# A change to a kernel

A Trainium2 kernel in Tile for eight cores. Each change is traced through the code before it is run; then its result is given, and at the end why.

## The inputs

From the reference program:

~~~python
D_MODEL = 1024
BATCH = 1
SEQ = 512
DEPTH = 1
D_A = 1024
CONV_A = 3
D_B = 1024
CONV_B = 31
D_C = 1024
N_HEADS_C = 8
HEAD_C = D_C // N_HEADS_C
CHUNK = 128
N_BRANCH = 3
SPLITS = (D_A, 2 * D_A, 3 * D_A, 3 * D_A + D_B, 3 * D_A + 2 * D_B, 3 * D_A + 2 * D_B + 2 * D_C)
D_IN = 3 * D_A + 2 * D_B + 2 * D_C + N_BRANCH * D_MODEL
N_GROUPS_MOE = 4
EXPERTS_PER_GROUP = 8
N_EXPERTS = N_GROUPS_MOE * EXPERTS_PER_GROUP
TOP_K = 2
D_FF_EXPERT = 512
MOE_BLOCK = 128
RMS_EPS = 1e-6
LN_EPS = 1e-5
kernel_name = "hybrid_conv_gmlp_hmoe_encoder"
_drawn_inputs = setup_float32
def setup_float32(seed: int = 0) -> dict:
    key = jax.random.key(0)
    ks = jax.random.split(key, 26)
    def nrm(k, shape, scale):
        return jax.random.normal(k, shape, jnp.float32) * scale
    def gain(k, shape):
        return 1.0 + 0.02 * jax.random.normal(k, shape, jnp.float32)
    L, D = DEPTH, D_MODEL
    return {
        "x": nrm(ks[0], (BATCH, SEQ, D), 1.0),
        "norm_mix": gain(ks[1], (L, D)),
        "w_in": nrm(ks[2], (L, D, D_IN), D ** -0.5),
        "conv_a": nrm(ks[3], (L, CONV_A, D_A), CONV_A ** -0.5),
        "w_a_out": nrm(ks[4], (L, D_A, D), D_A ** -0.5),
        "conv_b": nrm(ks[5], (L, CONV_B, D_B), CONV_B ** -0.5),
        "ln_b_g": gain(ks[6], (L, D_B)),
        "ln_b_b": nrm(ks[7], (L, D_B), 0.02),
        "w_b_out": nrm(ks[8], (L, D_B, D), D_B ** -0.5),
        "ln_c_g": gain(ks[9], (L, D_C)),
        "ln_c_b": nrm(ks[10], (L, D_C), 0.02),
        "w_s": nrm(ks[11], (L, N_HEADS_C, CHUNK, CHUNK), CHUNK ** -0.5),
        "b_s": gain(ks[12], (L, N_HEADS_C, CHUNK)),
        "w_c_out": nrm(ks[13], (L, D_C, D), D_C ** -0.5),
        "w_o": nrm(ks[14], (L, D, D), D ** -0.5),
        "norm_ffn": gain(ks[15], (L, D)),
        "w_group": nrm(ks[16], (L, D, N_GROUPS_MOE), D ** -0.5),
        "b_group": nrm(ks[17], (L, N_GROUPS_MOE), 0.01),
        "w_router": nrm(ks[18], (L, D, N_EXPERTS), D ** -0.5),
        "b_router": nrm(ks[19], (L, N_EXPERTS), 0.01),
        "w1": nrm(ks[20], (L, N_EXPERTS, D, D_FF_EXPERT), D ** -0.5),
        "w3": nrm(ks[21], (L, N_EXPERTS, D, D_FF_EXPERT), D ** -0.5),
        "w2": nrm(ks[22], (L, N_EXPERTS, D_FF_EXPERT, D), D_FF_EXPERT ** -0.5),
        "norm_final": gain(ks[23], (D,)),
    }
def setup_float32(seed=0):
    import zlib
    import numpy as np
    out = dict(_drawn_inputs(seed))
    spreads = {}
    factors = {'ln_b_g': 14.351,
     'ln_b_b': 16.005,
     'ln_c_g': 17.052,
     'ln_c_b': 17.515,
     'b_s': 16.673,
     'b_group': 23.65,
     'b_router': 19.996,
     'norm_final': 8.436,
     'norm_ffn': 4.401}
    for name, (base, spread) in spreads.items():
        noise = np.random.default_rng([zlib.crc32(name.encode()), seed]).standard_normal(out[name].shape)
        drawn = base * np.exp(spread * noise) if base else spread * noise
        out[name] = __import__('jax').numpy.asarray(drawn.astype(out[name].dtype))
    for name, factor in factors.items():
        out[name] = (out[name] * factor).astype(out[name].dtype)
    return out
def setup_inputs():
    return {k: jnp.asarray(v).astype(jnp.bfloat16) for k, v in setup_float32(0).items()}
~~~

## The kernel

This version passes the check below. Parts that the changes do not touch are left out, as marked.

~~~python
import concourse.bass as bass
import concourse.tile as tile
from concourse import mybir
DT = mybir.dt
F32, F32R, BF16, F16, U32, I32 = DT.float32, DT.float32r, DT.bfloat16, DT.float16, DT.uint32, DT.int32
AF = mybir.ActivationFunctionType
ALU = mybir.AluOpType
AX = mybir.AxisListType
PSUM = bass.MemoryType.PSUM
GROUPS = [list(range(8))]
D = 1024
T = 512
FF = 512
NCH = 4
CORES = ("core_a", "core_b", "hbm")
def input_shard_spec():
    return {
# ... lines 18 to 22 left out
        "w_o": (None, None, CORES),
# ... lines 24 to 32 left out
def kernel(tc, ins, outs):
# ... lines 34 to 36 left out
    def pool(**kw):
        p = tc.tile_pool(**kw)
        pools.append(p)
        return p.__enter__()
    const = pool(name="const", bufs=1)
    scr = pool(name="scr", bufs=1)
    ps = pool(name="ps", bufs=7, space=PSUM)
# ... lines 44 to 50 stand in the diff
        for i, n in enumerate(("w1", "w3", "w2")):
            OFS[f"{n}_{g}"] = 76 + 24 * g + 8 * i
    ORDER = ["val", "gate", "v", "u", "xa", "ca", "ba", "ga", "gc", "gb"]
    for i, n in enumerate(ORDER):
        OFS["w_" + n] = 55.5 + 4 * (i % 5)
# ... lines 56 to 62 stand in the diff
    ov = pool(name="ov", bufs=1)
    def big(shape, dtype, name):
        return ov.tile(shape, dtype, name=name, offset=int(OFS[name] * KB))
    def bank(shape, dtype=F32):
        return ps.tile(shape, dtype, tag="bank", name="bank")
    pid = nc.sync.partition_id()
    pid_v = nc.vector.partition_id()
    ctx = nc.allow_non_contiguous_dma(reason="weight column slices")
# ... lines 71 to 73 left out
    xt = big([128, NCH, D], BF16, "xt")
    xin = ins["x"][0].rearrange("(c p) d -> p c d", p=128)
    w_in = ins["w_in"][0].rearrange("(k p) n -> p k n", p=128)
    BL = dict(xa=0, ba=1, ca=2, val=3, gate=4, u=5, v=6, ga=7, gb=8, gc=9)
# ... lines 78 to 80 left out
    def load_w(nme):
        w = big([128, 8, 128], BF16, "raw_" + nme)
        nc.sync.dma_start(out=w[:], in_=w_in[:, :, bass.ds(pid * 128 + BL[nme] * 1024, 128)])
        wraw[nme] = w
    def conv_w(nme, eng=None):
        r = big([128, 8, 128], F32R, "w_" + nme)
        if eng is None:
            nc.gpsimd.tensor_copy(out=r[:], in_=wraw[nme][:])
        else:
            nc.scalar.activation(out=r[:], in_=wraw[nme][:], func=AF.Copy)
        wr[nme] = r
    g8 = const.tile([8, 128], BF16, name="g8")
    rows = const.tile([46, 128], BF16, name="rows")
    nc.sync.dma_start(out=g8[:], in_=ins["norm_mix"][0].rearrange("(k p) -> k p", p=128))
# ... lines 95 to 99 left out
    nc.sync.dma_start(out=rows[0:31, :], in_=ins["conv_b"][0])
# ... lines 101 to 104 left out
    identf = const.tile([128, 128], F32, name="identf")
    nc.gpsimd.memset(identf[:], 1.0)
    nc.gpsimd.affine_select(out=identf[:], in_=identf[:], pattern=[[-1, 128]], compare_op=ALU.is_equal,
                            fill=0.0, base=0, channel_multiplier=1)
    nhalf = const.tile([128, NCH], F32, name="nhalf")
    nc.vector.memset(nhalf[:], -0.5)
    warm = const.tile([128, 1], F32, name="warm")
    nc.scalar.activation(out=warm[:], in_=nhalf[:, 0:1], func=AF.Gelu_apprx_tanh)
    identb = const.tile([128, 128], BF16, name="identb")
    nc.vector.tensor_copy(out=identb[:], in_=identf[:])
    onesb = const.tile([128, 128], BF16, name="onesb")
    nc.gpsimd.memset(onesb[:], 1.0)
    onesf = big([128, 128], F32, "onesf")
    nc.gpsimd.memset(onesf[:], 1.0)
    ident2 = const.tile([128, 128], BF16, name="ident2")
    nc.vector.tensor_scalar_mul(out=ident2[:], in0=identf[:], scalar1=2.0)
    hident = big([128, 128], F32, "hident")
    nc.vector.tensor_scalar_mul(out=hident[:], in0=identf[:], scalar1=0.5)
    def inv_sqrt(dst, src):
        nc.gpsimd.tensor_tensor(out=dst, in0=src, in1=nhalf[:, 0:src.shape[1]], op=ALU.pow)
    for lo_, n, src in (
        (31, 3, ins["conv_a"][0]),
        (34, 1, ins["ln_c_g"][:, :]),
        (35, 1, ins["ln_c_b"][:, :]),
        (36, 1, ins["ln_b_g"][:, :]),
        (37, 1, ins["ln_b_b"][:, :]),
        (38, 8, ins["norm_ffn"][0].rearrange("(k p) -> k p", p=128)),
    ):
        nc.gpsimd.dma_start(out=rows[lo_:lo_ + n, :], in_=src)
    pfill = psf.tile([128, T], F32, name="pfill")
    ofill = big([128, T], BF16, "fill")
    nc.vector.memset(ofill[:], 1.0)
    def fill(n, src=None):
        src = ofill[:] if src is None else src
        for _ in range(n):
            nc.tensor.matmul(pfill[:, 0:src.shape[1]], lhsT=src[:, 0:128], rhs=src, start=True, stop=True)
    zp = wt([128, T + 32], F32R, "zp")
    nc.gpsimd.memset(zp[:, 0:16].bitcast(F32), 0.0)
    nc.gpsimd.memset(zp[:, 16 + T:].bitcast(F32), 0.0)
    AGP = "R p f -> S p R f"
    lc_sa = const.tile([128, 8, 2 * NCH], F32, name="lc_sa")
    lb_sa = const.tile([128, 8, 2 * NCH], F32, name="lb_sa")
    ZC = big([128, 8, T], F16, "ZC")
    ZA = big([128, 8, T], F16, "ZA")
    ZB = big([128, 8, T], F16, "ZB")
    MT = [big([128, 8, 256], F16, f"MT{h}") for h in range(2)]
    block = tc.collective(replica_groups=GROUPS, sems=7,
                          shared_outs=[t[:] for t in (lc_sa, lb_sa, ZC, ZA, ZB, *MT)])
    cc = block.__enter__()
    s0, sl, sc, sa_, sb, *sm_ = cc.sems
# ... lines 155 to 162 left out
    hT = big([128, 8, T], F32R, "hT")
# ... lines 164 to 195 left out
    xs = const.tile([128, NCH, 128], BF16, name="xs")
    def proj(nme, ks=range(8), p=None):
# ... lines 198 to 201 left out
    def allgather(dst, src, pat):
        with tc.collective(replica_groups=GROUPS, shared_outs=[dst], sems=1) as cc:
            (recv,) = cc.sems
            inc = cc.remote_dma_broadcast_einops(dst, src, remote_sem=recv, repeat=pat)
            cc.wait_inc(recv, inc, acquire=[dst])
    def ln_finish(sa, nme):
        sm = const.tile([128, 2 * NCH], F32, name=nme + "_sm")
        nc.vector.tensor_reduce(out=sm[:], in_=sa[:].rearrange("p r f -> p f r"), axis=AX.X, op=ALU.add)
        m2 = const.tile([128, NCH], F32, name=nme + "_m2")
        nc.vector.scalar_tensor_tensor(out=m2[:], in0=sm[:, 0:NCH], scalar=1.0 / D / D, in1=sm[:, 0:NCH],
                                       op0=ALU.mult, op1=ALU.mult)
        rstd = const.tile([128, NCH], F32, name=nme + "_rstd")
        nc.vector.scalar_tensor_tensor(out=rstd[:], in0=sm[:, NCH:], scalar=1.0 / D, in1=m2[:], op0=ALU.mult,
                                       op1=ALU.subtract)
        nc.vector.tensor_scalar(out=rstd[:], in0=rstd[:], scalar1=0.0, scalar2=1e-5, op0=ALU.max, op1=ALU.add)
        inv_sqrt(rstd[:], rstd[:])
        mv = const.tile([128, NCH], F32, name=nme + "_mv")
        nc.vector.tensor_scalar_mul(out=mv[:], in0=sm[:, 0:NCH], scalar1=1.0 / D)
        return mv, rstd
    def sumsq(dst, src):
        sq = scr.tile([128, 128], F32, name="sq", tag="sq")
        nc.vector.scalar_tensor_tensor(out=sq[:], in0=src, scalar=1.0, in1=src, op0=ALU.mult, op1=ALU.mult,
                                       accum_out=dst)
    diag = big([128, 31, 128], F32R, "diag")
    todo = list(range(31))
    def diags(n, eng):
        for _ in range(min(n, len(todo))):
            k = todo.pop(0)
            if eng is nc.vector:
                nc.vector.tensor_scalar_mul(out=diag[:, k, :], in0=hident[:], scalar1=cb[:, k:k + 1])
            else:
                nc.scalar.activation(out=diag[:, k, :], in_=hident[:], func=AF.Copy, scale=cb[:, k:k + 1])
    load_w("u")
    nc.sync.dma_start(out=wsb[:], in_=ins["w_s"][0, 0])
    nc.sync.dma_start(out=bs_row[:], in_=ins["b_s"][0])
    for nme in ("xa", "ca", "ba", "ga", "gc", "gb"):
        load_w(nme)
    conv_w("v")
    rsd = big([128, NCH, 128], F32, "rsd")
    nc.vector.tensor_mul(out=rsd[:], in0=identf[:].unsqueeze(1).to_broadcast((128, NCH, 128)),
                         in1=rs[:].unsqueeze(2).to_broadcast((128, NCH, 128)))
    nc.vector.tensor_copy(out=xs[:], in_=xt[:, :, bass.ds(pid_v * 128, 128)])
    p_rs = bank([128, T])
    nc.tensor.matmul(p_rs[:], lhsT=onesf[:], rhs=rsd[:].rearrange("p c f -> p (c f)"), start=True, stop=True)
    p = bank([128, 46], BF16)
    nc.tensor.transpose(p[:], rows[:], identb[0:46, 0:46])
# ... lines 248 to 252 left out
    RSB = wt([128, T], F32, "RSB")
    nc.scalar.activation(out=RSB[:], in_=p_rs[:], func=AF.Copy)
# ... lines 255 to 257 left out
    val = wt([128, T], F32, "val")
# ... lines 259 to 262 left out
    sg = wt([128, T], F32, "sg")
    nc.vector.tensor_mul(out=sg[:], in0=p[:], in1=RSB[:])
    nc.scalar.activation(out=sg[:], in_=sg[:], func=AF.Tanh, scale=0.5)
    diags(2, nc.vector)
    nc.vector.scalar_tensor_tensor(out=zp[:, 16:16 + T], in0=sg[:], scalar=1.0, in1=val[:], op0=ALU.add, op1=ALU.mult)
# ... lines 268 to 270 left out
    vraw = wt([128, T], F32, "vraw")
# ... lines 272 to 278 left out
    pz = bank([128, T])
    def taps(lo_, hi_):
        for k in range(lo_, hi_):
            nc.tensor.matmul(pz[:], lhsT=diag[:, k, :], rhs=zp[:, 1 + k:1 + k + T], start=k == 0, stop=k == 30)
    def to_tokens(dst, src, st):
        p = bank([128, NCH, 128])
        for c in range(NCH):
            nc.tensor.transpose(p[:, c, :], src[:, c * 128:(c + 1) * 128], identf[:])
        for c in range(NCH):
            nc.scalar.activation(out=dst[:, c, :], in_=p[:, c, :], func=AF.Copy, accum_out=st[:, c:c + 1])
            sumsq(st[:, NCH + c:NCH + c + 1], dst[:, c, :])
    taps(0, 8)
# ... lines 291 to 296 stand in the diff
        if after:
            nc.gpsimd.memset(t[:, 0, 0:1], 0.0)
        nc.sync.dma_start(out=t[:], in_=ins[nme][0].rearrange("(k p) n -> p k n", p=128))
        wo[nme] = t
    WX = {n: ins[n][0].rearrange("e (k p) f -> e p k f", p=128) for n in ("w1", "w3", "w2")}
    W1, W3, W2 = {}, {}, {}
    WD = dict(w1=W1, w3=W3, w2=W2)
    def load_expert(nme, g, after=False):
        shape = [128, 4, D] if nme == "w2" else [128, 8, FF]
        t = big(shape, BF16, f"{nme}_{g}")
        if after:
            nc.gpsimd.memset(t[:, 0, 0:1], 0.0)
        nc.sync.dma_start(out=t[:], in_=WX[nme][bass.ds(pid + 8 * g, 1)].rearrange("o p k f -> (o p) k f"))
        WD[nme][g] = t
    inc = cc.remote_dma_broadcast_einops(lc_sa[:], lc_st[:], remote_sem=s0, repeat=AGP)
    cc.wait_inc(s0, inc, acquire=[lc_sa[:]])
    pw = bank([128, 128], BF16)
    nc.tensor.transpose(pw[:], wsb[:], identb[:])
# ... lines 315 to 319 left out
    load_expert("w1", 0)
# ... lines 321 to 323 left out
    nc.sync.dma_start(out=wgr_b[:, 0:4], in_=ins["w_group"][0])
    nc.sync.dma_start(out=wgr_b[:, 4:36], in_=ins["w_router"][0])
    bias_b = const.tile([128, 36], BF16, name="bias_b")
    nc.sync.dma_start(out=bias_b[:, 0:4], in_=ins["b_group"][0].partition_broadcast(128))
    nc.sync.dma_start(out=bias_b[:, 4:36], in_=ins["b_router"][0].partition_broadcast(128))
    gfin_b = const.tile([128, 512], BF16, name="gfin_b")
    for h in range(2):
        nc.sync.dma_start(out=gfin_b[h * 64:(h + 1) * 64, :],
                          in_=ins["norm_final"][h * 512:(h + 1) * 512].partition_broadcast(64))
    load_expert("w3", 0)
    taps(8, 20)
    p2 = bank([128, 2, 128])
    nc.tensor.matmul(p2[:, 0, :], lhsT=onesb[:], rhs=wsTb[:], start=True, stop=True)
    nc.tensor.matmul(p2[:, 1, :], lhsT=onesb[0:1, :], rhs=bs_row[:], start=True, stop=True)
    rct = const.tile([128, 128], F32, name="rct")
    nc.scalar.activation(out=rct[:], in_=p2[:, 0, :], func=AF.Copy, scale=lcb)
    nc.vector.tensor_add(out=rct[:], in0=rct[:], in1=p2[:, 1, :])
    RSB2 = wt([128, T], F32, "RSB2")
# ... lines 342 to 346 left out
    tp = wt([128, T + 2], F32, "tp")
    nc.vector.memset(tp[:, 0:1], 0.0)
    nc.vector.memset(tp[:, T + 1:], 0.0)
    ya_in = wt([128, T], F16, "ya_in")
    yb_in = wt([128, T], F16, "yb_in")
    G = {}
    def gate(nme, p):
        t = wt([128, T], F32, "t_" + nme)
        nc.vector.tensor_mul(out=t[:], in0=p[:], in1=RSB[:])
        nc.scalar.activation(out=t[:], in_=t[:], func=AF.Tanh, scale=0.5)
        G[nme] = t
    zc = wt([128, T], F32, "zc")
    nc.scalar.activation(out=zc[:], in_=pz[:], func=AF.Copy)
    p_u = proj("u", range(0, 4))
    zt = wt([128, NCH, 128], F32, "zt")
    lb_st = const.tile([128, 2 * NCH], F32, name="lb_st")
    to_tokens(zt, zc, lb_st)
    proj("u", range(4, 8), p_u)
# ... lines 365 to 370 stand in the diff
    nc.scalar.activation(out=warm[:], in_=warm[:], func=AF.Exp)
    vn = wt([128, NCH, 128], F32R, "vn")
    for c in range(NCH):
        nc.vector.tensor_scalar(out=vn[:, c, :], in0=v[:, c, :], scalar1=vm[:, c:c + 1], scalar2=vr[:, c:c + 1],
                                op0=ALU.subtract, op1=ALU.mult)
    conv_w("gc")
    p_xa = proj("xa")
    pc = bank([128, NCH, 128])
    for c in range(NCH):
        nc.tensor.matmul(pc[:, c, :], lhsT=vn[:, c, :], rhs=wsT[:], start=True, stop=True)
    xa = wt([128, T], F32, "xa")
    nc.vector.tensor_mul(out=xa[:], in0=p_xa[:], in1=RSB2[:])
    p = proj("ca")
    cc.wait_inc(sl, inc_l, acquire=[lb_sa[:]])
    zm, zr = ln_finish(lb_sa, "lb")
    gt = wt([128, NCH, 128], F32, "gt")
    nc.vector.scalar_tensor_tensor(out=gt[:], in0=pc[:], scalar=lcg,
                                   in1=rct[:].unsqueeze(1).to_broadcast((128, NCH, 128)), op0=ALU.mult, op1=ALU.add)
# ... lines 389 to 394 stand in the diff
        nc.vector.tensor_scalar(out=zn[:, c, :], in0=zt[:, c, :], scalar1=zm[:, c:c + 1], scalar2=zr[:, c:c + 1],
                                op0=ALU.subtract, op1=ALU.mult)
    nc.vector.tensor_mul(out=tp[:, 1:1 + T], in0=p[:], in1=xa[:])
    p_ba = proj("ba")
    pzn = bank([128, T])
    for c in range(NCH):
        nc.tensor.transpose(pzn[:, c * 128:(c + 1) * 128], zn[:, c, :], identf[:])
    t0 = wt([128, T], F32, "t0")
    nc.vector.tensor_scalar_mul(out=t0[:], in0=tp[:, 0:T], scalar1=ca_w[:, 0:1])
    nc.vector.scalar_tensor_tensor(out=t0[:], in0=tp[:, 1:1 + T], scalar=ca_w[:, 1:2], in1=t0[:],
                                   op0=ALU.mult, op1=ALU.add)
    p_ga = proj("ga")
    sh = wt([128, T], F32, "sh")
    th = wt([128, T], F32, "th")
    nc.scalar.activation(out=sh[:], in_=pzn[:], func=AF.Identity, scale=hbg, bias=hbb)
    nc.scalar.activation(out=th[:], in_=pzn[:], func=AF.Tanh, scale=hbg, bias=hbb)
    nc.vector.scalar_tensor_tensor(out=t0[:], in0=tp[:, 2:2 + T], scalar=ca_w[:, 2:3], in1=t0[:],
                                   op0=ALU.mult, op1=ALU.add)
    nc.vector.tensor_mul(out=t0[:], in0=t0[:], in1=RSB[:])
    nc.vector.scalar_tensor_tensor(out=yb_in[:], in0=th[:], scalar=1.0, in1=sh[:], op0=ALU.add, op1=ALU.mult)
    inc_b = cc.remote_dma_broadcast_einops(ZB[:], yb_in[:], remote_sem=sb, repeat=AGP)
# ... lines 416 to 421 stand in the diff
    cc.wait_inc(sc, inc_c, acquire=[ZC[:]])
# ... lines 423 to 429 stand in the diff
                   allow_small_or_imprecise_dtypes=True)
    meta = const.tile([128, NCH, 3], F16, name="meta")
# ... lines 432 to 446 stand in the diff
    nc.vector.tensor_copy(out=biasf[:], in_=bias_b[:])
    macc = wt([128, T], F32, "macc")
    tmp = wt([128, T], F32, "tmp")
# ... lines 450 to 462 stand in the diff
            if i == 2:
# ... lines 464 to 470 stand in the diff
                                scalar2=None, op0=ALU.is_equal)
    pair = const.tile([128, 128], F32, name="pair")
    nc.vector.tensor_copy(out=pair[:], in_=identf[:])
# ... lines 474 to 507 stand in the diff
        r0, r1 = cc.sems
        inc = cc.remote_dma_broadcast_einops(LG[:], lg[:], remote_sem=r0, repeat="R p c f -> S p R c f")
        inc1 = cc.remote_dma_broadcast_einops(X2[:], x2b[:], remote_sem=r1, repeat="R p c f -> S p R c f")
        cc.wait_inc(r0, inc, acquire=[LG[:]])
        L = const.tile([128, NCH, 37], F32, name="L")
        nc.vector.tensor_reduce(out=L[:, :, 36], in_=LG[:, :, :, 36].rearrange("p r c -> p c r"), axis=AX.X, op=ALU.add)
        rt = const.tile([128, NCH], F32, name="rt")
        nc.vector.tensor_scalar(out=rt[:], in0=L[:, :, 36], scalar1=1.0 / D, scalar2=1e-6, op0=ALU.mult, op1=ALU.add)
        inv_sqrt(rt[:], rt[:])
# ... lines 517 to 618 stand in the diff
            nc.vector.tensor_scalar_min(out=cnt[:, 0:4], in0=c2[:], scalar1=128.0)
# ... lines 620 to 628 stand in the diff
        shp = [nc.tensor.shape_register(g) for g in range(5)]
# ... lines 630 to 639 stand in the diff
        xe = big([128, 8, 4, 128], BF16, "xe")
        def matmul_n(g, o, lhsT, rhs, start, stop):
            if not start:
                o, rhs = o.shape_from_register(shp[g]), rhs.shape_from_register(shp[g])
            nc.tensor.matmul(o, lhsT=lhsT, rhs=rhs, start=start, stop=stop)
        def gather(k):
            p = bank([128, 512])
            for c in range(NCH):
                matmul_n(4, p[:], X2s[:, k, c, :], S[:, c, :], c == 0, c == NCH - 1)
# ... lines 649 to 651 left out
            else:
                nc.scalar.activation(out=o, in_=p[:], func=AF.Copy, scale=gffn[:, k:k + 1])
        def up(g):
            pa = bank([128, 4, 128])
            pb = bank([128, 4, 128])
# ... lines 657 to 660 left out
            sa = wt([128, 4, 128], F32, f"sa{g % 2}")
            nc.scalar.activation(out=sa[:], in_=pa[:], func=AF.Silu)
            ac = wt([128, 4, 128], BF16, f"ac{g % 2}")
            nc.vector.tensor_mul(out=ac[:], in0=sa[:], in1=pb[:])
            acs[g] = ac
        def down(g):
            ye = big([128, D], BF16, f"ye{g % 2}")
            for h in range(2):
                p = bank([128, 512])
                for f in range(4):
                    nc.tensor.matmul(p[:], lhsT=acs[g][:, f, :], rhs=W2[g][:, f, h * 512:(h + 1) * 512],
                                     start=f == 0, stop=f == 3)
                if h == 0:
# ... lines 674 to 682 stand in the diff
        for g in range(4):
            for c in range(NCH):
                nc.tensor.matmul(pm[:, g, 0:3], lhsT=S[:, c, g * 128:(g + 1) * 128], rhs=meta[:, c, :],
                                 start=c == 0, stop=c == NCH - 1)
        nc.vector.tensor_copy(out=ms[:], in_=pm[:, :, 0:3])
        ixf = const.tile([128, 4], F32, name="ixf")
        nc.vector.tensor_scalar(out=ixf[:], in0=ms[:, :, 2], scalar1=-4096.0, scalar2=4096.0, op0=ALU.mult,
                                op1=ALU.add)
        nc.vector.tensor_add(out=ixf[:], in0=ixf[:], in1=ms[:, :, 0])
        nc.vector.tensor_copy(out=idx[:], in_=ixf[:])
        up(0)
        for g in range(1, 4):
# ... lines 695 to 704 stand in the diff
        moe_round(1)
# ... lines 706 to 738 stand in the diff
        p.__exit__(None, None, None)
~~~

## The check

Each version is built for the chip and then run in the instruction-level simulator with its race detector on. The run must end, and the outputs must be finite and agree with the reference within bounds. A version can fail by a data race, a semaphore race, a deadlock, NaN or inf, wrong values, a read of memory that it has not written, or a refusal by the build. The simulator fills memory that was never written with NaN and refuses most reads of bytes that still belong to an earlier tile. Tile gives a tile its slot at its first write; tiles of one tag take their slots in the order in which the code first writes them, while other ready work may be reordered; a deadlock over slots is found when the kernel is built. The race detector takes semaphore waits and drains, with what follows from them, as order. Queue order serves between TensorE's matmuls and transposes, except in the row-tile case below; on another engine it does not order a compute instruction's write after an earlier compute instruction's read, whatever the distance. It also counts as data races, when nothing orders them, two engines on one PSUM bank and 32-partition quadrant, reads included; two matmuls from different row tiles of one tiling mode into one bank and quadrant; and two Pool instructions in which different Q7 cores both read or both write the same 16 partitions, the cores being counted from each operand's start partition. A wait on an engine's compute instruction covers its earlier compute instructions. Most reads of SBUF or PSUM bytes last written under another tensor's name are refused, padding included.

## Change 1, to the kernel above

~~~diff
--- before.py
+++ after.py
@@ -44,7 +44,7 @@
     psf = pool(name="psf", bufs=1, space=PSUM)
     dram = pool(name="dram", bufs=1, space=bass.MemoryType.DRAM)
     KB = 1024
-    OFS = dict(ZC=0, ZA=8, ZB=16, hT=24, diag=40, LG=0, Y=0, OF=8, X2s=8, MT0=124, MT1=128, X2=24,
+    OFS = dict(ZC=0, ZA=8, ZB=16, hT=24, diag=40, LG=0, Y0=0, Y1=4, OF0=16, OF1=64, X2s=8, MT0=124, MT1=128, X2=24,
                xe=32, ye0=20, ye1=22, w1_3=40, w3_3=48, w2_3=56, zero=73,
                xt=84, junk0=92, junk1=94, rsd=96, onesf=98, hident=98.5, fill=99)
     for g in range(3):
@@ -56,7 +56,7 @@
         OFS["raw_" + n] = 100 + 2 * i
     WOF = dict(vraw=16.5, RSB=0, RSB2=2, v=4, vn=6, u=8, val=10, sg=12, zp=14, gt=4, zc=10, zt=12, xa=6, tp=16.5, t0=20.75,
                zn=18.75, sh=4, th=8, t_ga=22.75, t_gc=24.75, t_gb=26.75, macc=14, tmp=16.5, x2T=10, S=18.75,
-               sa0=0, sa1=2, ac0=4, ac1=5, yc_in=28.75, ya_in=29.75, yb_in=30.75, m16_0=6, m16_1=6.5, x2b=7, of=12, pair=14, iota=8)
+               sa0=0, sa1=2, ac0=4, ac1=5, yc_in=28.75, ya_in=29.75, yb_in=30.75, m16_0=6, m16_1=6.5, x2b=7, of0=12, of1=12.5, pair=14, iota=8, islot=9, x2q=16.5)
     wk = pool(name="wk", bufs=1)
     def wt(shape, dtype, name):
         return wk.tile(shape, dtype, name=name, offset=int(WOF[name] * KB))
@@ -291,6 +291,12 @@
     v = wt([128, NCH, 128], F32, "v")
     lc_st = const.tile([128, 2 * NCH], F32, name="lc_st")
     to_tokens(v, vraw, lc_st)
+    ybuf = dram.tile([T, D], BF16, name="ybuf")
+    zero = [const.tile([128, 256], BF16, name=f"zero{i}") for i in range(2)]
+    nc.gpsimd.memset(zero[0][:], 0.0)
+    def zero_rows(c, i=0):
+        nc.sync.dma_start(out=ybuf[c * 128:(c + 1) * 128, :].rearrange("p (a f) -> p a f", a=4),
+                          in_=zero[i][:].unsqueeze(1).to_broadcast((128, 4, 256)))
     wo = {}
     def load_wo(nme, after=False):
         t = const.tile([128, 8, 128], BF16, name=nme)
@@ -365,6 +371,7 @@
     inc_l = cc.remote_dma_broadcast_einops(lb_sa[:], lb_st[:], remote_sem=sl, repeat=AGP)
     load_wo("w_b_out", True)
     load_wo("w_o", True)
+    zero_rows(0)
     u = wt([128, T], F32, "u")
     nc.vector.tensor_mul(out=u[:], in0=p_u[:], in1=RSB[:])
     nc.scalar.activation(out=u[:], in_=u[:], func=AF.Gelu_apprx_tanh)
@@ -389,6 +396,9 @@
     yc_in = wt([128, T], F16, "yc_in")
     nc.vector.tensor_mul(out=yc_in[:], in0=gt[:].rearrange("p c f -> p (c f)"), in1=u[:])
     inc_c = cc.remote_dma_broadcast_einops(ZC[:], yc_in[:], remote_sem=sc, repeat=AGP)
+    nc.gpsimd.memset(zero[1][:], 0.0)
+    zero_rows(1, 1)
+    zero_rows(2, 1)
     conv_w("gb")
     zn = wt([128, NCH, 128], F32, "zn")
     for c in range(NCH):
@@ -416,6 +426,7 @@
     nc.vector.tensor_mul(out=ya_in[:], in0=p_ba[:], in1=t0[:])
     inc_a = cc.remote_dma_broadcast_einops(ZA[:], ya_in[:], remote_sem=sa_, repeat=AGP)
     load_expert("w2", 0, True)
+    zero_rows(3, 1)
     gate("ga", p_ga)
     gate("gc", proj("gc"))
     gate("gb", proj("gb"))
@@ -423,7 +434,7 @@
     cc.wait_inc(sb, inc_b, acquire=[ZB[:]])
     cc.wait_inc(sa_, inc_a, acquire=[ZA[:]])
     upper = const.tile([128, 128], BF16, name="upper")
-    nc.gpsimd.affine_select(out=upper[:], in_=onesb[:], pattern=[[1, 128]], compare_op=ALU.is_gt,
+    nc.gpsimd.affine_select(out=upper[:], in_=onesb[:], pattern=[[1, 128]], compare_op=ALU.is_ge,
                             fill=0.0, base=0, channel_multiplier=-1)
     iota = wt([128, 512], F16, "iota")
     nc.gpsimd.iota(out=iota[:], pattern=[[1, 512]], base=1, channel_multiplier=0,
@@ -432,15 +443,19 @@
     nc.gpsimd.iota(out=meta[:, :, 0], pattern=[[128, NCH]], base=0, channel_multiplier=1,
                    allow_small_or_imprecise_dtypes=True)
     nc.gpsimd.memset(meta[:, :, 2], 1.0)
-    gofs = const.tile([128, 4], F32, name="gofs")
-    nc.gpsimd.iota(out=gofs[:], pattern=[[128, 4]], base=1, channel_multiplier=0,
+    eps6 = const.tile([128, 1], F32, name="eps6")
+    nc.gpsimd.memset(eps6[:], 1e-6)
+    ones1 = const.tile([128, 1], F32, name="ones1")
+    nc.gpsimd.memset(ones1[:], 1.0)
+    gofs = const.tile([1, NCH], BF16, name="gofs")
+    nc.gpsimd.iota(out=gofs[:], pattern=[[512, NCH]], base=0, channel_multiplier=0,
+                   allow_small_or_imprecise_dtypes=True)
+    islot = wt([128, 512], F16, "islot")
+    nc.gpsimd.iota(out=islot[:], pattern=[[512, 4], [1, 128]], base=1, channel_multiplier=0,
                    allow_small_or_imprecise_dtypes=True)
     tokf = const.tile([128, NCH], F32, name="tokf")
     nc.gpsimd.iota(out=tokf[:], pattern=[[128, NCH]], base=1, channel_multiplier=1,
                    allow_small_or_imprecise_dtypes=True)
-    ybuf = dram.tile([T, D], BF16, name="ybuf")
-    zero = big([128, D], BF16, "zero")
-    nc.gpsimd.memset(zero[:], 0.0)
     gw = const.tile([128, 36], F32, name="gw")
     nc.vector.tensor_scalar_mul(out=gw[:], in0=wgr_b[:], scalar1=gffn[:, bass.ds(pid_v, 1)])
     biasf = const.tile([128, 36], F32, name="biasf")
@@ -450,13 +465,13 @@
     m16 = [wt([128, 256], F16, f"m16_{h}") for h in range(2)]
     inc_m = []
     for i, (Z, wn, gn) in enumerate(((ZC, "w_c_out", "gc"), (ZB, "w_b_out", "gb"), (ZA, "w_a_out", "ga"))):
-        p = bank([128, T])
-        for h in range(2 if i == 2 else 1):
+        p = [bank([128, T]) for h in range(2 if i == 2 else 1)]
+        for h in range(len(p)):
             hs_ = slice(h * 256, (h + 1) * 256) if i == 2 else slice(0, T)
             for r in range(8):
-                nc.tensor.matmul(p[:, hs_], lhsT=wo[wn][:, r, :], rhs=Z[:, r, hs_], start=r == 0, stop=r == 7)
+                nc.tensor.matmul(p[h][:, hs_], lhsT=wo[wn][:, r, :], rhs=Z[:, r, hs_], start=r == 0, stop=r == 7)
             dst = macc if i == 0 else tmp
-            nc.vector.scalar_tensor_tensor(out=dst[:, hs_], in0=G[gn][:, hs_], scalar=1.0, in1=p[:, hs_], op0=ALU.add,
+            nc.vector.scalar_tensor_tensor(out=dst[:, hs_], in0=G[gn][:, hs_], scalar=1.0, in1=p[h][:, hs_], op0=ALU.add,
                                            op1=ALU.mult)
             if i == 1:
                 nc.vector.tensor_add(out=macc[:], in0=macc[:], in1=tmp[:])
@@ -464,7 +479,6 @@
                 nc.vector.tensor_add(out=m16[h][:], in0=macc[:, hs_], in1=tmp[:, hs_])
                 inc_m.append(cc.remote_dma_broadcast_einops(MT[h][:], m16[h][:], remote_sem=sm_[h], repeat=AGP))
     load_expert("w1", 1, True)
-    load_expert("w3", 1, True)
     own = const.tile([128, NCH, 64], BF16, name="own")
     for c in range(NCH):
         nc.vector.tensor_scalar(out=own[:, c, :], in0=iota[:, bass.ds(pid_v * 64, 64)], scalar1=tokf[:, c:c + 1],
@@ -474,34 +488,42 @@
     nc.vector.tensor_add(out=pair[:, 0:64], in0=pair[:, 0:64], in1=identf[:, 64:128])
     nc.vector.tensor_add(out=pair[:, 64:128], in0=pair[:, 64:128], in1=identf[:, 0:64])
     Z3 = ZC[:, 0, :]
-    px = bank([128, T])
-    for c in range(NCH):
-        nc.tensor.matmul(px[:, c * 128:(c + 1) * 128], lhsT=xs[:, c, :], rhs=ident2[:], start=c == 0, stop=False,
-                         skip_group_check=True)
-    fill(14, Z3)
+    px = [bank([128, 256]) for h in range(2)]
+    for c in range(NCH):
+        nc.tensor.matmul(px[c // 2][:, c % 2 * 128:(c % 2 + 1) * 128], lhsT=xs[:, c, :], rhs=ident2[:], start=c % 2 == 0,
+                         stop=False, skip_group_check=True)
+    fill(9, Z3)
     for h in range(2):
         cc.wait_inc(sm_[h], inc_m[h], acquire=[MT[h][:]])
     block.__exit__(None, None, None)
-    for h in range(2):
-        for r in range(8):
-            nc.tensor.matmul(px[:, h * 256:(h + 1) * 256], lhsT=wo["w_o"][:, r, :], rhs=MT[h][:, r, :], start=False,
-                             stop=r == 7, skip_group_check=True)
     x2T = wt([128, T], F32, "x2T")
-    nc.scalar.activation(out=x2T[:], in_=px[:], func=AF.Copy, scale=0.5)
+    x2q = wt([128, T], F32, "x2q")
     pts = [bank([128, 2, 128]), bank([128, 2, 128])]
-    for c in range(NCH):
-        nc.tensor.transpose(pts[c // 2][:, c % 2, :], x2T[:, c * 128:(c + 1) * 128], identf[:])
-    pl = bank([128, NCH, 36])
-    for c in range(NCH):
-        nc.tensor.matmul(pl[:, c, :], lhsT=x2T[:, c * 128:(c + 1) * 128], rhs=gw[:], start=True, stop=True)
+    pl = bank([128, NCH, 37])
     lg = const.tile([128, NCH, 37], F32, name="lg")
-    for c in range(NCH):
-        sq = scr.tile([128, 128], F32, name="sq", tag="sq")
-        nc.scalar.activation(out=sq[:], in_=pts[c // 2][:, c % 2, :], func=AF.Square, accum_out=lg[:, c, 36:37])
     x2b = wt([128, NCH, 128], BF16, "x2b")
     for h in range(2):
-        nc.vector.tensor_copy(out=x2b[:, 2 * h:2 * h + 2, :], in_=pts[h][:])
-    nc.vector.tensor_copy(out=lg[:, :, 0:36], in_=pl[:])
+        hs_ = slice(h * 256, (h + 1) * 256)
+        for r in range(8):
+            nc.tensor.matmul(px[h][:], lhsT=wo["w_o"][:, r, :], rhs=MT[h][:, r, :], start=False,
+                             stop=r == 7, skip_group_check=True)
+        nc.scalar.activation(out=x2T[:, hs_], in_=px[h][:], func=AF.Copy, scale=0.5)
+        nc.scalar.activation(out=x2q[:, hs_], in_=px[h][:], func=AF.Square, scale=0.5)
+    def logits(h):
+        for c in (2 * h, 2 * h + 1):
+            nc.tensor.matmul(pl[:, c, 0:36], lhsT=x2T[:, c * 128:(c + 1) * 128], rhs=gw[:], start=True, stop=True)
+        for c in (2 * h, 2 * h + 1):
+            nc.tensor.matmul(pl[:, c, 36:37], lhsT=x2q[:, c * 128:(c + 1) * 128], rhs=ones1[:], start=True, stop=True)
+    def x2_tokens(h):
+        for c in (2 * h, 2 * h + 1):
+            nc.tensor.transpose(pts[h][:, c % 2, :], x2T[:, c * 128:(c + 1) * 128], identf[:])
+    logits(0)
+    x2_tokens(0)
+    logits(1)
+    x2_tokens(1)
+    nc.vector.tensor_copy(out=x2b[:, 0:2, :], in_=pts[0][:])
+    nc.vector.tensor_copy(out=lg[:], in_=pl[:])
+    nc.vector.tensor_copy(out=x2b[:, 2:4, :], in_=pts[1][:])
     LG = big([128, 8, NCH, 37], F32, "LG")
     X2 = big([128, 8, NCH, 128], BF16, "X2")
     with tc.collective(replica_groups=GROUPS, shared_outs=[LG[:], X2[:]], sems=2) as cc:
@@ -517,102 +539,90 @@
         nc.vector.tensor_reduce(out=L[:, :, 0:36], in_=LG[:, :, :, 0:36].rearrange("p r c f -> p c f r"), axis=AX.X,
                                 op=ALU.add)
         cc.wait_inc(r1, inc1, acquire=[X2[:]])
-    for c in range(NCH):
-        if c == 0:
-            nc.gpsimd.memset(zero[:, 0:1], 0.0)
-        nc.sync.dma_start(out=ybuf[c * 128:(c + 1) * 128, :], in_=zero[:])
+    load_expert("w3", 1, True)
     load_expert("w2", 1, True)
-    for g in (2, 3):
-        for nme in ("w1", "w3", "w2"):
-            load_expert(nme, g, True)
+    for nme, g in (("w1", 2), ("w3", 2), ("w1", 3), ("w3", 3), ("w2", 2), ("w2", 3)):
+        load_expert(nme, g, True)
     X2s = big([128, 8, NCH, 128], BF16, "X2s")
     def scale_x2(c):
-        nc.scalar.activation(out=X2s[:, :, c, :], in_=X2[:, :, c, :], func=AF.Copy, scale=rt[:, c:c + 1])
-    scale_x2(0)
+        if c == 3:
+            nc.gpsimd.tensor_scalar_mul(out=X2s[:, :, c, :], in0=X2[:, :, c, :], scalar1=rt[:, c:c + 1])
+        else:
+            nc.scalar.activation(out=X2s[:, :, c, :], in_=X2[:, :, c, :], func=AF.Copy, scale=rt[:, c:c + 1])
+    scale_x2(3)
     lo = const.tile([128, NCH, 36], F32, name="lo")
-    nc.vector.tensor_mul(out=lo[:], in0=L[:, :, 0:36], in1=rt[:].unsqueeze(2).to_broadcast((128, NCH, 36)))
-    nc.vector.tensor_add(out=lo[:], in0=lo[:], in1=biasf[:].unsqueeze(1).to_broadcast((128, NCH, 36)))
+    for c in range(NCH):
+        nc.vector.scalar_tensor_tensor(out=lo[:, c, :], in0=L[:, c, 0:36], scalar=rt[:, c:c + 1], in1=biasf[:],
+                                       op0=ALU.mult, op1=ALU.add)
     gm = const.tile([128, NCH], F32, name="gm")
     nc.vector.reduce_max(out=gm[:], in_=lo[:, :, 0:4], axis=AX.X)
+    gmB = gm[:].unsqueeze(2).to_broadcast((128, NCH, 4))
+    other = const.tile([128, NCH, 4], F32, name="other")
+    nc.vector.tensor_tensor(out=other[:], in0=lo[:, :, 0:4], in1=gmB, op=ALU.is_lt)
     gd = const.tile([128, NCH, 4], F32, name="gd")
-    nc.vector.tensor_sub(out=gd[:], in0=lo[:, :, 0:4], in1=gm[:].unsqueeze(2).to_broadcast((128, NCH, 4)))
-    oh = const.tile([128, NCH, 4], F32, name="oh")
-    nc.vector.tensor_scalar(out=oh[:], in0=gd[:], scalar1=0.0, scalar2=None, op0=ALU.is_equal)
+    nc.vector.tensor_sub(out=gd[:], in0=lo[:, :, 0:4], in1=gmB)
+    em = const.tile([128, NCH, 4, 8], F32, name="em")
+    nc.vector.scalar_tensor_tensor(out=em[:], in0=other[:].unsqueeze(3).to_broadcast((128, NCH, 4, 8)), scalar=-1e30,
+                                   in1=lo[:, :, 4:36].rearrange("p c (g e) -> p c g e", g=4), op0=ALU.mult, op1=ALU.add)
+    scale_x2(0)
     ge = const.tile([128, NCH, 4], F32, name="ge")
     nc.scalar.activation(out=ge[:], in_=gd[:], func=AF.Exp)
     scale_x2(1)
+    mx = const.tile([128, NCH, 8], F32, name="mx")
+    for c in range(NCH):
+        nc.vector.max(out=mx[:, c, :], in_=em[:, c].rearrange("p g e -> p (g e)"))
+    me = em[:, :, :, bass.ds(pid_v, 1)].rearrange("p c g o -> p c (g o)")
+    selg = const.tile([128, NCH, 4], BF16, name="selg")
+    nc.vector.tensor_tensor(out=selg[:], in0=me, in1=mx[:, :, 1:2].to_broadcast((128, NCH, 4)), op=ALU.is_ge)
+    fill(12, LG[:].rearrange("p r c f -> p (r c f)")[:, 0:256].bitcast(BF16))
+    pp = bank([128, NCH, 4])
+    pc = bank([128, 4])
+    for c in range(NCH):
+        nc.tensor.matmul(pp[:, c, :], lhsT=onesb[0:1, :], rhs=gofs[:], start=True, stop=False)
+        for b in range(c):
+            nc.tensor.matmul(pp[:, c, :], lhsT=onesb[:], rhs=selg[:, b, :], start=False, stop=False)
+        nc.tensor.matmul(pp[:, c, :], lhsT=upper[:], rhs=selg[:, c, :], start=False, stop=True)
+    for c in range(NCH):
+        nc.tensor.matmul(pc[:], lhsT=onesb[:], rhs=selg[:, c, :], start=c == 0, stop=c == NCH - 1)
+    fill(5, X2[:, 0].rearrange("p c f -> p (c f)"))
+    dd = const.tile([128, NCH, 2], F32, name="dd")
+    nc.vector.tensor_reduce(out=dd[:, :, 0], in_=me, axis=AX.X, op=ALU.max)
+    nc.vector.tensor_sub(out=dd[:, :, 0], in0=dd[:, :, 0], in1=mx[:, :, 0])
+    nc.vector.tensor_sub(out=dd[:, :, 1], in0=mx[:, :, 1], in1=mx[:, :, 0])
+    slot = const.tile([128, NCH], F32, name="slot")
+    sj = const.tile([128, NCH, 4], F32, name="sj")
+    for c in range(NCH):
+        nc.vector.scalar_tensor_tensor(out=sj[:, c, :], in0=selg[:, c, :], scalar=1.0, in1=pp[:, c, :], op0=ALU.mult,
+                                       op1=ALU.mult, accum_out=slot[:, c:c + 1])
+    cnt = const.tile([128, 6], I32, name="cnt")
+    top_f = const.tile([128, 1], F32, name="top_f")
+    counts = const.tile([128, 4], F32, name="counts")
+    S = wt([128, NCH, 512], BF16, "S")
+    def select(c):
+        nc.vector.tensor_scalar(out=S[:, c, :], in0=islot[:], scalar1=slot[:, c:c + 1], scalar2=None, op0=ALU.is_equal)
+    nc.vector.tensor_reduce(out=top_f[:], in_=pc[:], axis=AX.X, op=ALU.max)
+    nc.vector.tensor_scalar(out=cnt[:, 0:4], in0=pc[:], scalar1=1.0, scalar2=128.0, op0=ALU.max, op1=ALU.min)
+    nc.vector.tensor_scalar(out=cnt[:, 4:5], in0=top_f[:], scalar1=1.0, scalar2=128.0, op0=ALU.max, op1=ALU.min)
+    for c in range(NCH):
+        select(c)
+    ed = const.tile([128, NCH, 2], F32, name="ed")
+    nc.scalar.activation(out=ed[:], in_=dd[:], func=AF.Exp)
     scale_x2(2)
     gsum = const.tile([128, NCH], F32, name="gsum")
     nc.vector.tensor_reduce(out=gsum[:], in_=ge[:], axis=AX.X, op=ALU.add)
-    e4 = const.tile([128, NCH, 4, 8], F32, name="e4")
-    nc.vector.tensor_mul(out=e4[:], in0=lo[:, :, 4:36].rearrange("p c (g e) -> p c g e", g=4),
-                         in1=oh[:].unsqueeze(3).to_broadcast((128, NCH, 4, 8)))
-    el = const.tile([128, NCH, 8], F32, name="el")
-    nc.vector.tensor_reduce(out=el[:], in_=e4[:].rearrange("p c g e -> p c e g"), axis=AX.X, op=ALU.add)
-    m1 = const.tile([128, NCH], F32, name="m1")
-    nc.vector.reduce_max(out=m1[:], in_=el[:], axis=AX.X)
-    is1 = const.tile([128, NCH, 8], F32, name="is1")
-    nc.vector.tensor_tensor(out=is1[:], in0=el[:], in1=m1[:].unsqueeze(2).to_broadcast((128, NCH, 8)), op=ALU.is_equal)
-    el2 = const.tile([128, NCH, 8], F32, name="el2")
-    nc.vector.scalar_tensor_tensor(out=el2[:], in0=is1[:], scalar=-1e30, in1=el[:], op0=ALU.mult, op1=ALU.add)
-    m2 = const.tile([128, NCH], F32, name="m2")
-    nc.vector.reduce_max(out=m2[:], in_=el2[:], axis=AX.X)
-    is2 = const.tile([128, NCH, 8], F32, name="is2")
-    nc.vector.tensor_tensor(out=is2[:], in0=el2[:], in1=m2[:].unsqueeze(2).to_broadcast((128, NCH, 8)), op=ALU.is_equal)
-    dd = const.tile([128, NCH], F32, name="dd")
-    nc.vector.tensor_sub(out=dd[:], in0=m2[:], in1=m1[:])
-    ed = const.tile([128, NCH], F32, name="ed")
-    nc.scalar.activation(out=ed[:], in_=dd[:], func=AF.Exp)
-    scale_x2(3)
-    me1 = is1[:, :, bass.ds(pid_v, 1)].rearrange("p c o -> p (c o)")
-    me2 = is2[:, :, bass.ds(pid_v, 1)].rearrange("p c o -> p (c o)")
-    sel = const.tile([128, NCH], F32, name="sel")
-    nc.vector.tensor_add(out=sel[:], in0=me1, in1=me2)
-    selg = const.tile([128, NCH, 4], BF16, name="selg")
-    nc.vector.tensor_mul(out=selg[:], in0=oh[:], in1=sel[:].unsqueeze(2).to_broadcast((128, NCH, 4)))
-    pp = bank([128, NCH, 4])
-    pc = bank([128, 4])
-    for c in range(NCH):
-        nc.tensor.matmul(pc[:], lhsT=onesb[:], rhs=selg[:, c, :], start=c == 0, stop=c == NCH - 1)
-    for c in range(NCH):
-        nc.tensor.matmul(pp[:, c, :], lhsT=upper[:], rhs=selg[:, c, :], start=True, stop=c == 0)
-        for b in range(c):
-            nc.tensor.matmul(pp[:, c, :], lhsT=onesb[:], rhs=selg[:, b, :], start=False, stop=b == c - 1)
     den = const.tile([128, NCH], F32, name="den")
-    nc.vector.scalar_tensor_tensor(out=den[:], in0=ed[:], scalar=1.0, in1=gsum[:], op0=ALU.add, op1=ALU.mult)
-    wt1 = const.tile([128, NCH], F32, name="wt1")
-    nc.vector.reciprocal(out=wt1[:], in_=den[:])
-    wt2 = const.tile([128, NCH], F32, name="wt2")
-    nc.vector.tensor_mul(out=wt2[:], in0=wt1[:], in1=ed[:])
-    wa = const.tile([128, NCH], F32, name="wa")
-    nc.vector.tensor_mul(out=wa[:], in0=me1, in1=wt1[:])
-    wb = const.tile([128, NCH], F32, name="wb")
-    nc.vector.tensor_mul(out=wb[:], in0=me2, in1=wt2[:])
-    nc.vector.tensor_add(out=meta[:, :, 1], in0=wa[:], in1=wb[:])
-    cnt = const.tile([128, 6], I32, name="cnt")
-    top_f = const.tile([128, 1], F32, name="top_f")
-    nc.vector.tensor_reduce(out=top_f[:], in_=pc[:], axis=AX.X, op=ALU.max)
-    nc.vector.tensor_scalar(out=cnt[:, 4:5], in0=top_f[:], scalar1=1.0, scalar2=128.0, op0=ALU.max, op1=ALU.min)
+    nc.vector.scalar_tensor_tensor(out=den[:], in0=ed[:, :, 1], scalar=1.0, in1=gsum[:], op0=ALU.add, op1=ALU.mult)
+    nc.vector.reciprocal(out=den[:], in_=den[:])
+    nc.vector.tensor_mul(out=meta[:, :, 1], in0=ed[:, :, 0], in1=den[:])
     nc.vector.tensor_copy(out=cnt[:, 5:6], in_=top_f[:])
-    nc.vector.tensor_scalar(out=cnt[:, 0:4], in0=pc[:], scalar1=1.0, scalar2=128.0, op0=ALU.max, op1=ALU.min)
-    pos = const.tile([128, NCH, 4], F32, name="pos")
-    nc.vector.tensor_copy(out=pos[:], in_=pp[:])
-    counts = const.tile([128, 4], F32, name="counts")
     nc.vector.tensor_copy(out=counts[:], in_=pc[:])
     sched.__exit__(None, None, None)
     sched = tc.manual_schedule(engines={mybir.EngineType.SP, mybir.EngineType.PE, mybir.EngineType.Pool})
     sched.__enter__()
     gB = gffn.unsqueeze(2)
     def moe_round(rnd):
-        sl4 = const.tile([128, NCH, 4], F32, name="sl4")
-        selm = const.tile([128, NCH, 4], F32, name="selm")
-        nc.vector.scalar_tensor_tensor(out=selm[:], in0=pos[:], scalar=128.0 * (rnd + 1), in1=selg[:],
-                                       op0=ALU.is_lt, op1=ALU.mult)
-        nc.vector.tensor_add(out=sl4[:], in0=pos[:], in1=gofs[:].unsqueeze(1).to_broadcast((128, NCH, 4)))
+        scatters = []
         if rnd:
-            nc.vector.scalar_tensor_tensor(out=selm[:], in0=pos[:], scalar=128.0 * rnd, in1=selm[:],
-                                           op0=ALU.is_ge, op1=ALU.mult)
-            nc.vector.tensor_scalar_add(out=sl4[:], in0=sl4[:], scalar1=-128.0 * rnd)
             c2 = const.tile([128, 4], F32, name="c2")
             nc.vector.tensor_scalar(out=c2[:], in0=counts[:], scalar1=-128.0 * rnd, scalar2=1.0, op0=ALU.add,
                                     op1=ALU.max)
@@ -620,9 +630,9 @@
             nc.vector.tensor_scalar(out=c2[:, 0:1], in0=top_f[:], scalar1=-128.0 * rnd, scalar2=1.0, op0=ALU.add,
                                     op1=ALU.max)
             nc.vector.tensor_scalar_min(out=cnt[:, 4:5], in0=c2[:, 0:1], scalar1=128.0)
-        nc.vector.tensor_mul(out=sl4[:], in0=sl4[:], in1=selm[:])
-        slot = const.tile([128, NCH], F32, name="slot")
-        nc.vector.tensor_reduce(out=slot[:], in_=sl4[:], axis=AX.X, op=ALU.add)
+            nc.vector.tensor_scalar_add(out=slot[:], in0=slot[:], scalar1=-128.0)
+            for c in range(NCH):
+                select(c)
         _, ns = nc.values_load_multi_w_load_instructions(
             cnt[0:1, 0:5], engines=[mybir.EngineType.PE], min_val=1, max_val=128,
             skip_runtime_bounds_check_because="clamped to 1..128")
@@ -630,10 +640,6 @@
         for g in range(4):
             nc.tensor.move_shape([shp[g]], [[(1, ns[g])]])
         nc.tensor.move_shape([shp[4]], [[(1, ns[4]), (128, 4)]])
-        S = wt([128, NCH, 512], BF16, "S")
-        for c in range(NCH):
-            nc.vector.tensor_scalar(out=S[:, c, :], in0=iota[:], scalar1=slot[:, c:c + 1], scalar2=None,
-                                    op0=ALU.is_equal)
         ms = const.tile([128, 4, 3], F32, name="ms")
         idx = const.tile([128, 4], U32, name="idx")
         acs = {}
@@ -674,9 +680,12 @@
                     nc.vector.tensor_scalar_mul(out=ye[:, 0:512], in0=p[:], scalar1=ms[:, g, 1:2])
                 else:
                     nc.scalar.activation(out=ye[:, 512:], in_=p[:], func=AF.Copy, scale=ms[:, g, 1:2])
-            nc.gpsimd.indirect_dma_start(out=ybuf[:, :],
+            sc_ = nc.gpsimd.indirect_dma_start(out=ybuf[:, :],
                                          out_offset=bass.IndirectOffsetOnAxis(ap=idx[:, g:g + 1], axis=0),
                                          in_=ye[:], in_offset=None, bounds_check=T - 1, oob_is_err=False)
+            for o in scatters:
+                tc.declare_no_dep(sc_.ins, o.ins, reason="different rows")
+            scatters.append(sc_)
         for k in range(8):
             gather(k)
         pm = bank([128, 4, 4])
@@ -695,10 +704,11 @@
             up(g)
             down(g - 1)
         down(3)
-    Y = big([128, 8, 512], BF16, "Y")
-    block = tc.collective(replica_groups=GROUPS, shared_outs=[Y[:]], sems=1)
+    Y = [big([128, 8, 256], BF16, f"Y{q}") for q in range(2)]
+    OF = [big([128, 8, 256], BF16, f"OF{q}") for q in range(2)]
+    block = tc.collective(replica_groups=GROUPS, shared_outs=[t[:] for t in Y + OF], sems=4)
     cc = block.__enter__()
-    (recv,) = cc.sems
+    sy, so = cc.sems[0:2], cc.sems[2:4]
     moe_round(0)
     top = nc.values_load(cnt[0:1, 5:6], min_val=0, max_val=T, skip_runtime_bounds_check_because="a count of tokens")
     with tc.If(top > 128):
@@ -706,33 +716,42 @@
         with tc.If(top > 256):
             moe_round(2)
             moe_round(3)
-    po = bank([128, 512])
+    po = [bank([128, 256]) for q in range(2)]
     for h in range(2):
         for c in range(NCH):
-            nc.tensor.matmul(po[h * 64:(h + 1) * 64, :], lhsT=own[:, c, :], rhs=X2[:, h * 4:(h + 1) * 4, c, :],
-                             start=c == 0, stop=False, skip_group_check=True)
-    inc = cc.remote_dma_broadcast_einops(Y[:], ybuf[:, :], remote_sem=recv,
-                                         rearrange="R (S t) (h d) -> S (h t) R d", sizes={"h": 2})
+            for q in range(2):
+                nc.tensor.matmul(po[q][h * 64:(h + 1) * 64, :], lhsT=own[:, c, :],
+                                 rhs=X2[:, h * 4 + q * 2:h * 4 + q * 2 + 2, c, :],
+                                 start=c == 0, stop=False, skip_group_check=True)
+    yv = ybuf[:, :].rearrange("t (h q d) -> t q h d", h=2, q=2)
+    incs = [cc.remote_dma_broadcast_einops(Y[q][:], yv[:, q], remote_sem=sy[q],
+                                           rearrange="R (S t) h d -> S (h t) R d") for q in range(2)]
+    nc.scalar.activation(out=warm[:], in_=warm[:], func=AF.Sqrt)
     fill(24, X2[:, 0].rearrange("p c f -> p (c f)"))
-    cc.wait_inc(recv, inc, acquire=[Y[:]])
+    fss = const.tile([128, 2], F32, name="fss")
+    pf = bank([128, 2])
+    for q in range(2):
+        cc.wait_inc(sy[q], incs[q], acquire=[Y[q][:]])
+        for r in range(8):
+            nc.tensor.matmul(po[q][:], lhsT=identb[:], rhs=Y[q][:, r, :], start=False, stop=r == 7, skip_group_check=True)
+        fsq = scr.tile([128, 256], BF16, name="fsq", tag="sq")
+        nc.scalar.activation(out=fsq[:], in_=po[q][:], func=AF.Square, accum_out=fss[:, q:q + 1])
+    for q in range(2):
+        nc.tensor.matmul(pf[:, 0:1], lhsT=pair[:], rhs=fss[:, q:q + 1], start=q == 0, stop=q == 1)
+    fr = const.tile([128, 1], F32, name="fr")
+    nc.scalar.activation(out=fr[:], in_=pf[:, 0:1], func=AF.Sqrt, scale=1.0 / D, bias=eps6[:])
+    nc.vector.reciprocal(out=fr[:], in_=fr[:])
+    oap = out[0].rearrange("(r t) d -> t r d", r=8)
+    for q in range(2):
+        of = wt([128, 256], BF16, f"of{q}")
+        nc.vector.scalar_tensor_tensor(out=of[:], in0=po[q][:], scalar=fr[:], in1=gfin_b[:, q * 256:(q + 1) * 256],
+                                       op0=ALU.mult, op1=ALU.mult)
+        inc = cc.remote_dma_broadcast_einops(OF[q][:], of[:], remote_sem=so[q], repeat=AGP)
+        cc.wait_inc(so[q], inc, acquire=[OF[q][:]])
     block.__exit__(None, None, None)
-    for r in range(8):
-        nc.tensor.matmul(po[:], lhsT=identb[:], rhs=Y[:, r, :], start=False, stop=r == 7, skip_group_check=True)
-    fsq = scr.tile([128, 512], BF16, name="fsq", tag="sq")
-    fss = const.tile([128, 1], F32, name="fss")
-    nc.scalar.activation(out=fsq[:], in_=po[:], func=AF.Square, accum_out=fss[:])
-    pf = bank([128, 2])
-    nc.tensor.matmul(pf[:, 0:1], lhsT=pair[:], rhs=fss[:], start=True, stop=True)
-    fr = const.tile([128, 1], F32, name="fr")
-    nc.vector.tensor_scalar(out=fr[:], in0=pf[:, 0:1], scalar1=1.0 / D, scalar2=1e-6, op0=ALU.mult, op1=ALU.add)
-    inv_sqrt(fr[:], fr[:])
-    of = wt([128, 512], BF16, "of")
-    nc.vector.scalar_tensor_tensor(out=of[:], in0=po[:], scalar=fr[:], in1=gfin_b[:], op0=ALU.mult, op1=ALU.mult)
-    OF = big([128, 8, 512], BF16, "OF")
-    allgather(OF[:], of[:], "R p f -> S p R f")
-    oap = out[0].rearrange("(r t) d -> t r d", r=8)
-    for h in range(2):
-        nc.sync.dma_start(out=oap[:, :, h * 512:(h + 1) * 512], in_=OF[h * 64:(h + 1) * 64, :, :])
+    for q in range(2):
+        for h in range(2):
+            nc.sync.dma_start(out=oap[:, :, h * 512 + q * 256:h * 512 + (q + 1) * 256], in_=OF[q][h * 64:(h + 1) * 64, :, :])
     sched.__exit__(None, None, None)
     ctx.__exit__(None, None, None)
     for p in reversed(pools):
~~~

### Trace

1. The hunks, in order.
- OFS and WOF: Y0=0, Y1=4, OF0=16, OF1=64; new work tiles of0, of1, islot=9, x2q=16.5.
- `ybuf` and two 256-column zero tiles are made early; four `zero_rows` DMAs are spread through the code.
- `upper` becomes inclusive. `gofs` becomes [1,4] bf16. `islot`, `eps6` and `ones1` are new.
- Branch i=2 and `px` use two banks each. The x2 tail gains `x2q`, and `pl` gains a 37th column.
- Routing is rewritten with `em`, `mx`, `selg`, `pp` and `slot`. `S` moves out of the round.
- Scatters carry `declare_no_dep`.
- The tail splits Y, OF and `po` in two, with four semaphores.

2. Offsets. Y[q] is 8·256·2 = 4 KiB, at 0..4 and 4..8. OF0 takes 16..20, below `ye0=20`. OF1 takes 64..68, above `w2_3`, which ends at 64. X2s (8..16), X2 (24..32) and xe (32..40) are disjoint from all four. The block claims Y and OF before `moe_round(0)`, so peers may write early, but nothing written by the rounds overlaps them. LG (0..4.625) is last read by the reduces and by `fill(12, LG...)`, both before the claim. The old `w_` slots under 64..68 belong to projections long finished.

3. Work tiles. islot is 9..10, beside iota at 8..9, both over `th` (8..10), whose reader `yb_in` comes earlier. x2q is 16.5..18.5, over `tmp`, whose last reader writes m16. S begins at 18.75. of0 and of1 (12..13) lie over dead `zt`. The const pool gains 1 KiB of zeros, 1 KiB less for removed routing tiles, so growth is small.

4. Are the zeros in place before use? `memset(zero[0])` precedes `zero_rows(0)`, and `memset(zero[1])` precedes rows 1, 2 and 3. The source is [128,4,256] with a zero step, and a DMA source may repeat. Rows 0..511 are covered by c=0..3. The scatters write `ybuf` later as tracked writes of the same tile.

5. Split `px`. c=0 starts bank 0 at columns 0..127. c=1 does not start, but the bank's bits were cleared, so columns 128..255 are overwritten, as the Trainium skill's PSUM page states. c=2,3 do the same in bank 1. The w_o matmuls then add over 256 columns. x2T is 0.5·px and x2q is (0.5·px)². The matmul of x2q with `ones1` (written by memset) gives the sum of squares per token in column 36, as before. The old ACT Square is no longer needed.

6. Bank slots. Seven are available. At the x2 stage px takes 2, pl 1 and pts 2; branch i=2's two make 7 at most, and those drain through DVE without depending on the later tiles. Afterwards pp and pc, then one gather bank at a time, fit. The tail holds two `po` and `pf`. No cycle arises.

7. Selection. `other` is 1 for groups below the maximum; em = -1e30 + lo there. `mx` gives eight sorted maxima of 32; the first two lie in the best group. `me` takes the core's expert in each group, and `selg = me >= mx[1]`. The weight is exp(me−m1)/((1+exp(m2−m1))·gsum), which is 1/den for the first expert and ed/den for the second: the old formula. The maximum over groups excludes the -1e30 entries, so Exp sees modest values.

8. Slots. `pp[:,c,:]` starts with 512·g (0, 512, 1024, 1536, exact in bf16), adds earlier chunks, then the inclusive prefix. Each start clears the bank's bits, but chunk c's group is complete before chunk c+1 starts. A selected token gets 512g+pos, with pos from 1 to 512; an unselected one gets 0. `islot` holds 512g+1..512g+128, at most 1664, exact in fp16. For g=1, pos=1: 513 matches column 128. In round 1, minus 128: pos 129 becomes 513 and matches; pos 1 becomes 385 and matches nothing. In round 3, pos 128 becomes 512+128−384 = 256, again nothing. The subtraction accumulates because rounds run 1, 2, 3 in nested Ifs.

9. `scale_x2(3)` on Pool reads X2, rt and writes X2s, all SBUF. That is legal for GPSIMD. scalar_tensor_tensor with `pp` has one PSUM input. `em`'s operands have three free dims, but the (c g) pair of in0 and the (g e) pair of in1 each merge; the Trainium skill does not say more for this builder.

10. Do scatters of one round collide? A token is in one group, so the rows of g=0..3 on a core differ; empty slots give index 4096, out of bounds and dropped. Rounds still see each other since `scatters` restarts. Does the later broadcast of `ybuf` still wait on all four? `declare_no_dep` names only scatter pairs; the reader's own edges are not named. How the builder keeps several writers is not printed, so this stays a residual risk.

11. `fill(12, LG...[:, 0:256].bitcast(BF16))`: 256 fp32 become 512 bf16, half of them low mantissa halves. About one in 256 has an all-ones exponent, so some NaN or inf patterns enter the matmul and `pfill`. Does anything read them? Later fills use start=True, and no printed line reads `pfill`. No output is touched; only a checker of each PSUM write would object. This is the most exposed line.

12. Tail. yv is t,q,h,d with d=256; po[q] gets X2 blocks h·4+2q and the next, column h·512+q·256, matching yv, `gfin_b` and the output slice. Halves at partitions 0 and 64 start separately by quadrant, and the identity matmuls add. fss columns are summed in `pf` through `pair`. warm is exp of a number, so Sqrt is finite. Each core sends OF[q] before waiting for it, with its own semaphore, so no hang follows.

13. Weighing: arithmetic, offsets and banks close. The riskiest new access is the bit-cast LG fill, closed only by `pfill` being written with start=True and never read; next is the scatter exemption. The forecast is a pass, with E as the leading alternative.

Verdict before the run: it passes the check (chance of passing: 63 in 100).

### Result

The version produced NaN or inf.

~~~text
concourse.bass_interp.WorkerFailure: Worker process crashed during simulation: 1 (exit code 1), 2 (exit code 1), 4 (exit code 1), 5 (exit code 1), 6 (exit code 1), 7 (exit code 1), 8 (exit code 1)
Worker 1 raised bass_rust.NonfiniteError: the PE array's copy of I-840's weights has 32 nan elements, 0.1953125%
(The other workers' errors are in this exception's `raised`, and on stderr.)
~~~

## Trying a fix

Step 11 names the line, the bit-cast `fill(12, LG...)`, but expects NaN to be harmless. Its first 128 columns are weights: 8192 low halves, of which 1/256 is 32, and 32/16384 is worker 1's 0.1953125%. The repair must supply finite operands; LG's own fp32 values are.

~~~diff
--- before.py
+++ after.py
@@ -575,5 +575,5 @@
     selg = const.tile([128, NCH, 4], BF16, name="selg")
     nc.vector.tensor_tensor(out=selg[:], in0=me, in1=mx[:, :, 1:2].to_broadcast((128, NCH, 4)), op=ALU.is_ge)
-    fill(12, LG[:].rearrange("p r c f -> p (r c f)")[:, 0:256].bitcast(BF16))
+    fill(12, LG[:].rearrange("p r c f -> p (r c f)")[:, 0:256])
     pp = bank([128, NCH, 4])
     pc = bank([128, 4])
~~~

Without the bit-cast every operand is a finite fp32 logit partial or sum of squares. The fp32 matmul form already serves `p_rs` and the logits, and 256 output columns fit `pfill`. LG's reads, slots and order stay as they were, and the other fills read finite F16 or BF16 data. The remaining risk is a fault this one hid, chiefly the scatters' `declare_no_dep` edges, the later rounds, or the split tail. Chance of passing: 66 in 100.

The patched version passed the check.

The run confirms that the finite fp32 fill removes the error and that no further fault shows in the check; the patched version was not run on a chip. The patch removes the NaN operands that the check refuses and adds no order; no output depended on the fill before or after it. It gives up only the fill's form: 256 fp32 columns in place of 512 bf16 ones, behind the same read of `LG`. The scatter exemption ran inside the whole version and was not tested alone.

## Why change 1 failed

The deciding rule comes from the check and the message: "NaN or inf" is a failure that the check does not limit to the outputs, and the weights that the PE array loads for a matmul such as this fill are inspected, whether or not the product is read. The change adds this fill. The earlier `fill(14, Z3)`, now `fill(9, Z3)`, stands before the x2 tail, and `Z3` is read as its own F16.

On a chip only the checker objects: no printed line reads `pfill`, and each later fill has `start=True`, which the Trainium skill's PSUM page says overwrites the data.

The trace in hindsight. Step 11 found the line and nearly the right rate, then closed on the wrong test. It asked "Does anything read them?" and answered that only "a checker of each PSUM write would object". That assumed NaN counts only if it reaches an output, although the check lists "NaN or inf" among the failures without limiting it to outputs. The weights themselves were never counted, and a count makes the failure near certain on data like this. The step's "About one in 256" holds for the low halves alone; over all elements it is about one in 512.

Step 13 named this line the riskiest new access and still forecast a pass. The other fills show the contrast: `Z3` is read as its own F16, and `X2` as its own BF16.

Step 10's doubt about `declare_no_dep` is not a fault shown here: the patched version keeps those lines and passes. Step 3's "1 KiB less" of routing tiles was not itemised.

To carry over. When a dummy matmul reads a tile through a bit-cast to a narrower float, count the bit patterns that become NaN or inf among the operands it loads. An unread result does not excuse them where the check watches values on the way.
